# A change to a kernel

A Trainium2 kernel in raw Bass. Each change is traced through the code before it is run; then its result is given, and at the end why.

## The inputs

From the reference program:

~~~python
D_MODEL = 1024
BATCH = 1
SEQ = 256
DEPTH = 2
DEC_BATCH = 1
DEC_SEQ = 32
PAST_LEN = 128
CHUNK = 64
EPS = 1e-6
ROPE_THETA = 10000.0
NEG = -1e30
A_HEADS = 8
A_KV_HEADS = 2
A_GROUP = A_HEADS // A_KV_HEADS
A_HEAD_DIM = 64
WINDOW = 128
WIN_CHUNKS = WINDOW // CHUNK
A_SCALE = A_HEAD_DIM ** -0.5
B_HEADS = 8
B_NOPE = 64
B_ROPE = 32
B_V = 64
B_QK = B_NOPE + B_ROPE
Q_LORA = 256
KV_LORA = 128
B_SCALE = B_QK ** -0.5
Q_BLOCK = 128
MIX_WIDTH = A_HEADS * A_HEAD_DIM + B_HEADS * B_V
S0 = A_HEADS * A_HEAD_DIM
S1 = S0 + A_KV_HEADS * A_HEAD_DIM
S2 = S1 + A_KV_HEADS * A_HEAD_DIM
S3 = S2 + Q_LORA
S4 = S3 + KV_LORA
IN_WIDTH = S4 + B_ROPE
D_FF = 2816
N_EXPERTS = 8
TOP_K = 2
N_DENSE = (DEPTH + 1) // 2
N_MOE = DEPTH // 2
kernel_name = 'hybrid_swa_sink_mla_streaming_step'
~~~

The reference program's inputs, by name, type and shape:

~~~text
x_prompt: float32 [1, 256, 1024]
x_sample: float32 [1, 32, 1024]
cache_swa_k: float32 [2, 1, 128, 2, 64]
cache_swa_v: float32 [2, 1, 128, 2, 64]
cache_mla_ckv: float32 [2, 1, 128, 128]
cache_mla_krope: float32 [2, 1, 128, 32]
ln_attn: float32 [2, 1024]
w_in: float32 [2, 1024, 1184]
a_q_norm: float32 [2, 64]
a_k_norm: float32 [2, 64]
a_sinks: float32 [2, 8]
b_cq_norm: float32 [2, 256]
b_w_uq: float32 [2, 256, 768]
b_ckv_norm: float32 [2, 128]
b_w_ukv: float32 [2, 128, 1024]
b_qn_norm: float32 [2, 64]
b_qr_norm: float32 [2, 32]
b_kn_norm: float32 [2, 64]
b_kr_norm: float32 [2, 32]
w_o: float32 [2, 1024, 1024]
ln_ffn: float32 [2, 1024]
ffn_w_gate: float32 [1, 1024, 2816]
ffn_w_up: float32 [1, 1024, 2816]
ffn_w_down: float32 [1, 2816, 1024]
moe_router: float32 [1, 1024, 8]
moe_w_gate: float32 [1, 8, 1024, 2816]
moe_w_up: float32 [1, 8, 1024, 2816]
moe_w_down: float32 [1, 8, 2816, 1024]
~~~

## The kernel

This version passes the check below. Parts that the changes do not touch are left out, as marked.

~~~python
from contextlib import ExitStack
import concourse.bass as bass
from concourse import mybir
F32 = mybir.dt.float32
F32R = mybir.dt.float32r
I32 = mybir.dt.int32
U32 = mybir.dt.uint32
ALU = mybir.AluOpType
ACT = mybir.ActivationFunctionType
AX_X = mybir.AxisListType.X
P = 128
D = 1024
KD = D // P
SEQ, DEC = 256, 32
TOK = SEQ + DEC
ROWS = [P, P, DEC]
TOFF = [0, P, 2 * P]
CHUNK, WINDOW = 64, 128
HEADS, KVH, HD = 8, 2, 64
GRP = HEADS // KVH
NOPE, ROPE, VD, QK = 64, 32, 64, 96
QL, KL = 256, 128
S0, S1, S2 = HEADS * HD, HEADS * HD + KVH * HD, HEADS * HD + 2 * KVH * HD
S3, S4 = S2 + QL, S2 + QL + KL
IN_W = S4 + ROPE
# ... lines 26 to 28 left out
DEPTH = 2
# ... lines 30 to 32 left out
KOFF = [0, 128, 256, 384]
NKEY = 416
KROWS = [P, P, P, DEC]
KT_OF_TILE = [0, 1, 3]
KEYS_OF = [(0, 1), (0, 2), (2, 4)]
# ... lines 38 to 45 left out
RING = 6
# ... lines 47 to 59 left out
for _name, _w in (("a_q_norm", HD), ("a_k_norm", HD), ("b_cq_norm", QL), ("b_ckv_norm", KL), ("b_qn_norm", NOPE),
                  ("b_qr_norm", ROPE), ("b_kn_norm", NOPE), ("b_kr_norm", ROPE), ("a_sinks", HEADS)):
# ... lines 62 to 69 stand in the diff
TO_STEP = [STEPS - 4, STEPS - 2, STEPS - 1]
DENSE = [(m, i) for i in range(DCH) for m in ("gate", "up")] + [("down", c, g) for c in range(2) for g in range(6)]
def weight_plan():
# ... lines 73 to 81 stand in the diff
    return plan
def expert_plan():
# ... lines 84 to 93 left out
    def put(u, what, c=0):
# ... lines 95 to 106 left out
    return ev
def psum_plan():
# ... lines 109 to 130 stand in the diff
            if d >= 1:
                jobs.append(("ty", l, d - 1))
# ... lines 133 to 141 left out
def build(nc, a, out, consts):
    plan = weight_plan()
    slot_of, ready_at = {}, {}
    fills = [0] * RING
    for n, key in enumerate(plan):
# ... lines 147 to 152 left out
    before = {}
    for n, key in enumerate(plan):
# ... lines 155 to 159 left out
    for n, key in enumerate(plan):
        if key is not None and key not in DENSE:
            tally[n % RING] += 1
            used_at[key] = tally[n % RING]
    EXPERT = expert_plan()
# ... lines 165 to 168 left out
    jobs = {key: n for n, key in enumerate(psum_plan())}
    with ExitStack() as ctx:
        def sb(name, shape, dt=F32):
            return ctx.enter_context(nc.sbuf_tensor(name, shape, dt))
        def sem(name):
            return ctx.enter_context(nc.semaphore(name))
# ... lines 175 to 183 left out
        kc, vc, ckvc, krc = (sb("cache_" + n, [P, DEPTH, w]) for n, w in (("k", KVH * HD), ("v", KVH * HD), ("ckv", KL), ("kr", ROPE)))
        wr = sb("wr", [P, KD, NE])
        yT = sb("yT", [P, 2, 2, TOK])
# ... lines 187 to 200 left out
        XN, HT = 0, 3 * D
        PHASE = HT + KD * TOK
        xn = at("xn", XN, [P, 3, D])
        hT = at("hT", HT, [P, KD, TOK])
# ... lines 205 to 216 left out
        sq = carve("sq", IN_W)
        sqb = carve("sqb", HEADS * QK)
        qa = carve("qa", 2, S0)
        cqn = carve("cqn", 2, QL)
        tmp1 = carve("tmp1", S1)
        tmp2 = carve("tmp2", S1)
        sp_ = carve("sp_", 2, 4, 2 * P)
        pT = carve("pT", 2, 4, 2 * P)
        v_sb = carve("v_sb", 3, KVH * HD)
        ka = carve("ka", 3, KVH * HD)
        ckv = carve("ckv", 3, KL)
        kr = carve("kr", 3, ROPE)
        tmp0 = carve("tmp0", S1)
        rt0 = carve("rt0", ROPE * HEADS)
        rt1 = carve("rt1", ROPE * HEADS)
        rt2 = carve("rt2", ROPE * HEADS)
        st = carve("st", 16)
        sr = carve("sr", 16)
        rs = carve("rs", 16)
        qTa = carve("qTa", GRP, TOK)
        kTa = carve("kTa", NKEY)
        cqT = carve("cqT", 2, TOK)
        ckvT = carve("ckvT", NKEY)
        qkb = carve("qkb", 2, HEADS * QK)
        vb = carve("vb", KEYS, HEADS * VD)
        qTb = carve("qTb", HEADS, TOK)
# ... lines 243 to 248 stand in the diff
        aa = carve("aa", 2, 2, TOK)
        aT_hi = carve("aT_hi", FT, TOK, dt=F32R)
# ... lines 251 to 276 left out
        loaded_x = sem("loaded_x")
        loaded_c = sem("loaded_c")
# ... lines 279 to 284 stand in the diff
        bank_free = [sem(f"bank_free{i}") for i in range(4)]
        ln_done = sem("ln_done")
# ... lines 287 to 292 left out
        squares_z = sem("squares_z")
        mean_z = sem("mean_z")
        root_z = sem("root_z")
        rows_ready = sem("rows_ready")
        squares_i = sem("squares_i")
        mean_i = sem("mean_i")
        root_i = sem("root_i")
        item_ready = sem("item_ready")
# ... lines 301 to 305 left out
        stored = sem("stored")
# ... lines 307 to 333 left out
        def C(name, rows=P):
            at, w = CONST[name]
            return cst[0:rows, at:at + w]
        def G(name, l, rows=P):
            at, w = GAIN[name]
            return gains[0:rows, l, at:at + w]
        def pair(key, rows=P):
            p = jobs[key] % 4
            return ps[0:rows, 2 * p:2 * p + 2, :].rearrange("p a b -> p (a b)")
        def slot(key, n, w):
            s = slot_of[key]
            return ring[:, s, 0:n * w].rearrange("p (n w) -> p n w", n=n)
        def wait_full(eng, key):
            eng.wait_ge(bank_full[jobs[key] % 4], jobs[key] // 4 + 1)
        def wait_out(eng, key):
            eng.wait_ge(bank_free[jobs[key] % 4], jobs[key] // 4 + 1)
        def wait_room(eng, key):
            if jobs[key] >= 4:
                eng.wait_ge(bank_free[jobs[key] % 4], jobs[key] // 4)
        def full(ins, key):
            ins.then_inc(bank_full[jobs[key] % 4], 1)
        def free(ins, key):
            ins.then_inc(bank_free[jobs[key] % 4], 1)
        def norm_no(l, w, t):
            return 3 * (2 * l + w) + t + 1
        def bc(v, n):
            return v.unsqueeze(2).to_broadcast([v.shape[0], v.shape[1], n])
        def bh(v, n):
            return v.unsqueeze(1).to_broadcast([v.shape[0], n, v.shape[1]])
# ... lines 363 to 365 left out
        for n, key in enumerate(DENSE):
# ... lines 367 to 383 left out
        def moe_size(u):
            kind, c, h = EXPERT[u % len(EXPERT)]
            return 4 * WIDTH[c] if kind != "down" else WIDTH[c] // P // 2 * D
        GAINS_IN = 16 * len(GAIN) * DEPTH
        CACHES_IN = 16 * (1 + 4 * DEPTH)
        block = ctx.enter_context(nc.Block())
        @block.sync
        def _(sp):
            for t in range(2):
                sp.dma_start(xres[:, t, :], a["x_prompt"][0, t * P:(t + 1) * P, :]).then_inc(loaded_x, 16)
            sp.dma_start(xres[0:DEC, 2, :], a["x_sample"][0]).then_inc(loaded_x, 16)
            sp.dma_start(cst[:, :], consts).then_inc(loaded_c, 16)
            def source(key):
                kind = key[0]
                if kind == "in":
                    _, l, c, h = key
                    w = a["w_in"][l].rearrange("(k p) n -> p k n", p=P)
# ... lines 401 to 408 stand in the diff
                if kind in ("gate", "up"):
                    w = a["ffn_w_" + kind][0].rearrange("(k p) n -> p k n", p=P)
# ... lines 411 to 414 left out
            def slot_room(key):
                if key in DENSE:
                    sp.wait_ge(lo_ready, DENSE.index(key) + 1)
                else:
                    sp.wait_ge(w_used[slot_of[key]], used_at[key])
            for key in plan:
                if key is None:
                    continue
                if key in before:
# ... lines 424 to 429 stand in the diff
                if kind != "down":
                    n, wd = 4, WIDTH[c]
                    src = a["moe_w_" + kind][0, bass.ds(e, 1)].rearrange("o (k p) n -> p (o k) n", p=P)[:, 4 * h:4 * h + 4, CW * c:CW * c + wd]
                else:
                    n, wd = WIDTH[c] // P // 2, D
                    k0 = 4 * c + n * h
                    src = a["moe_w_down"][0].rearrange("e (k p) n -> p (e k) n", p=P)[:, bass.ds(e * FT + k0, n), :]
                sp.dma_start(ring[:, s, 0:n * wd].rearrange("p (n w) -> p n w", n=n), src).then_inc(w_ready[s], 16)
# ... lines 438 to 440 left out
            def load_expert(j, e):
                after = sp.snap((e + 1) % NE)
                for u in range(RING, len(EXPERT) + RING):
                    sp.wait_ge(lo_ready, j * len(EXPERT) + (ND + u - RING + 1))
# ... lines 445 to 447 left out
            sp.wait_ge(plan_ready, 1)
# ... lines 449 to 454 left out
        def _(pool):
            pool.dma_start(wr[:, :, :], a["moe_router"][0].rearrange("(k p) e -> p k e", p=P)).then_inc(loaded_cache, 16)
            for l in range(DEPTH):
                pool.dma_start(kc[:, l, :], a["cache_swa_k"][l, 0].rearrange("s h d -> s (h d)")).then_inc(loaded_cache, 16)
                pool.dma_start(vc[:, l, :], a["cache_swa_v"][l, 0].rearrange("s h d -> s (h d)")).then_inc(loaded_cache, 16)
                pool.dma_start(ckvc[:, l, :], a["cache_mla_ckv"][l, 0]).then_inc(loaded_cache, 16)
# ... lines 461 to 498 left out
        def _(act):
# ... lines 500 to 512 left out
            def moe_hi_part(j, u, first=False):
                s = u % RING
                if first:
                    act.wait_ge(w_ready[s], 16 * (base_fills[s] + u // RING + 1))
                else:
                    act.wait_ge(w_ready[s], j * (16 * per_expert) + 16 * (base_fills[s] + u // RING + 1))
# ... lines 519 to 523 left out
            def norm(l, w):
                for t in range(3):
# ... lines 526 to 531 left out
                    else:
                        wait_out(act, ("tz", KD - 1))
                    A(xn[0:r, t, :], xres[0:r, t, :], ACT.Square, accum_out=ssx[0:r, t:t + 1]).then_inc(sumsq_x, 1)
                for t in range(3):
                    r = ROWS[t]
                    act.wait_ge(sumsq_x, norm_no(l, w, t))
# ... lines 538 to 574 stand in the diff
                        wait_full(act, ("item", l, i))
                        v = pair(("item", l, i), r)
                        if n:
                            act.wait_ge(mean_i, n)
                        if kind == "q":
                            A(sqb[0:r, 0:512], v[:, 0:512], ACT.Square)
                            A(sqb[0:r, 512:768], v[:, 512:768], ACT.Square).then_inc(squares_i, 1)
# ... lines 582 to 585 left out
                                .then_inc(squares_i, 1)
                        act.wait_ge(mean_i, n + 1)
# ... lines 588 to 594 stand in the diff
                        b = g % 2
                        nk = sum(KROWS[KEYS_OF[t][0]:KEYS_OF[t][1]])
                        act.wait_ge(negmax_ready, len(GROUPS) * l + g + 1)
# ... lines 598 to 603 left out
                    if 1 <= g <= len(GROUPS):
# ... lines 605 to 609 left out
                        dst = pT[:, b].rearrange("p h (k c) -> p h k c", k=2)
                        if t == 0:
                            free(A(dst[:, :, 0, 0:r], v[:, :, 0, 0:r], ACT.Copy), key)
                        elif t == 1:
                            free(A(dst[:, :, :, 0:r], v[:, :, :, 0:r], ACT.Copy), key)
# ... lines 615 to 629 stand in the diff
                        free(A(hT[:, :, TOFF[t]:TOFF[t] + r], v[:, :, 0:r], ACT.Copy), ("to", l, t))
                for d in range(KD):
# ... lines 632 to 635 left out
                    if d == 0:
                        act.wait_ge(stored, 16 * 10 * (l + 1))
# ... lines 638 to 645 left out
                if l == 0:
                    wait_full(act, ("hf", 0, 2))
                    for t in range(3):
                        wait_out(act, ("hf", 0, t))
                        A(hT_hi[:, :, TOFF[t]:TOFF[t] + ROWS[t]], hT[:, :, TOFF[t]:TOFF[t] + ROWS[t]], ACT.Copy).then_inc(tok_hi, 1)
# ... lines 651 to 717 left out
        def _(dve):
            V = nc.vector
            steps = [0]
            def link(ins):
                steps[0] += 1
                ins.then_inc(dve_step, 1)
                dve.wait_ge(dve_step, steps[0])
# ... lines 725 to 737 left out
            def norm(l, w):
                for t in range(3):
# ... lines 740 to 742 left out
                    V.tensor_scalar(xn[0:r, t, :], xres[0:r, t, :], rsx[0:r, t:t + 1], None, ALU.mult).then_inc(xn_ready, 1)
                for t in range(3):
# ... lines 745 to 747 left out
                    c0 = KD * (2 * w + l)
                    v = pair(key).rearrange("p (k c) -> p k c", k=KD)[:, :, 0:r]
                    free(V.tensor_tensor(hT[:, :, TOFF[t]:TOFF[t] + r], v, bc(ln_cols[:, c0:c0 + KD], r), ALU.mult), key)
            def rotate(dst, src, name, l, t, heads, t1, t2, perm=False):
                rc, rsn, w = rot[name]
                r, cls, hw = ROWS[t], min(t, 1), w // 2
                x = src.rearrange("p (h w) -> p h w", h=heads) if len(src.shape) == 2 else src
                u = t1[0:r, 0:heads * w].rearrange("p (h w) -> p h w", h=heads)
                v = t2[0:r, 0:heads * w].rearrange("p (h w) -> p h w", h=heads)
                V.tensor_tensor(u, x, bh(rc[0:r, cls, :], heads), ALU.mult)
                V.tensor_tensor(v[:, :, 0:hw], x[:, :, hw:w], bh(rsn[0:r, cls, 0:hw], heads), ALU.mult)
                link(V.tensor_tensor(v[:, :, hw:w], x[:, :, 0:hw], bh(rsn[0:r, cls, hw:w], heads), ALU.mult))
                if perm:
                    u = u.rearrange("p (g i) w -> p g i w", g=KVH)
                    v = v.rearrange("p (g i) w -> p g i w", g=KVH)
                    dst = dst.rearrange("p (i g w) -> p g i w", g=KVH, i=GRP)
                    for g in range(KVH):
                        ins = V.tensor_tensor(dst[:, g], u[:, g], v[:, g], ALU.add)
                    return ins
                return V.tensor_tensor(dst, u, v, ALU.add)
# ... lines 768 to 805 stand in the diff
                        v = pair(("item", l, i), r)
                        dve.wait_ge(squares_i, n + 1)
                        if kind == "q":
                            s3 = sqb[0:r, :].rearrange("p (h w) -> p h w", h=HEADS)
                            V.reduce_sum(st[0:r, 0:8], s3[:, :, 0:NOPE], AX_X)
                            link(V.reduce_sum(st[0:r, 8:16], s3[:, :, NOPE:QK], AX_X))
# ... lines 812 to 817 stand in the diff
                        nk = sum(KROWS[KEYS_OF[t][0]:KEYS_OF[t][1]])
# ... lines 819 to 823 left out
                        dst = sp_[0:r, b, :, 0:nk]
# ... lines 825 to 831 left out
                        if typ == "a":
                            sink = G("a_sinks", l, r)[:, 4 * hg:4 * hg + 4]
                            link(V.scalar_tensor_tensor(out=mm[0:r, b, :], in0=mx[0:r, b, :], scalar=A_SCALE, in1=sink,
                                                        op0=ALU.mult, op1=ALU.max))
                            V.tensor_scalar(nb[0:r, b, :], mm[0:r, b, :], -1.0, None, ALU.mult)
# ... lines 837 to 869 stand in the diff
                        dve.wait_ge(exp_ready, len(GROUPS) * l + g)
# ... lines 871 to 875 left out
                    if g >= 2:
# ... lines 877 to 880 left out
                        c0 = (typ == "b") * 512 + hg * 256
# ... lines 882 to 1049 left out
        def _(pe):
            mm_ = nc.tensor.matmul
            tr = nc.tensor.transpose
            seen = set()
            def weights(key):
                if key not in seen:
                    seen.add(key)
                    pe.wait_ge(w_ready[slot_of[key]], ready_at[key])
            def used_up(ins, key):
                ins.then_inc(w_used[slot_of[key]], 1)
            pe.wait_ge(loaded_c, 16)
            pe.wait_ge(loaded_ln, 32)
            ident = C("ident")
            tr(ps[:, 0, 0:4 * KD], ln_rows[:, :], ident[0:4 * KD, 0:4 * KD]).then_inc(ln_done, 1)
# ... lines 1064 to 1078 left out
                full(ins, key)
            for l in range(DEPTH):
# ... lines 1081 to 1153 stand in the diff
                        k0 = KOFF[KEYS_OF[t][0]]
# ... lines 1155 to 1161 stand in the diff
                        v = pair(key, r)
                        for h4 in range(4):
# ... lines 1164 to 1170 left out
                    if 1 <= g <= len(GROUPS):
# ... lines 1172 to 1174 left out
                        pe.wait_ge(exp_ready, len(GROUPS) * l + g)
                        wait_room(pe, key)
                        v = pair(key).rearrange("p (h k c) -> p h k c", h=4, k=2)
                        for h4 in range(4):
                            for k, kt in enumerate(range(*KEYS_OF[t])):
# ... lines 1180 to 1196 stand in the diff
                        key = ("o", l, g - 2)
                        wait_out(pe, ("p", l, g - 2))
                        wait_room(pe, key)
                        kts = list(range(*KEYS_OF[t]))
                        for h4 in range(4):
                            for k, kt in enumerate(kts):
# ... lines 1203 to 1208 left out
                                else:
                                    val = v_sb[0:kr_, min(kt, 2), 64 * hg:64 * hg + 64]
# ... lines 1211 to 1218 stand in the diff
                        turn(("to", l, t), xn[:, t, :], ROWS[t])
                for t in range(3):
                    wait_out(pe, ("to", l, t))
                for d in range(KD + 1):
                    if d < KD:
                        key = ("wo", l, d)
                        wait_room(pe, key)
                        for k in range(KD):
                            wk = ("wo", l, d // 4, k // 4)
# ... lines 1228 to 1453 left out
~~~

## The check

Each version is built for the chip and then run in the instruction-level simulator with its race detector on. The run must end, and the outputs must be finite and agree with the reference within bounds. A version can fail by a data race, a semaphore race, a deadlock, NaN or inf, wrong values, a read of memory that it has not written, or a refusal by the build. The simulator fills memory that was never written with NaN and refuses most reads of bytes that still belong to an earlier tile. The race detector takes semaphore waits and drains, with what follows from them, as order. Queue order serves between TensorE's matmuls and transposes, except in the row-tile case below; on another engine it does not order a compute instruction's write after an earlier compute instruction's read, whatever the distance. It also counts as data races, when nothing orders them, two engines on one PSUM bank and 32-partition quadrant, reads included; two matmuls from different row tiles of one tiling mode into one bank and quadrant; and two Pool instructions in which different Q7 cores both read or both write the same 16 partitions, the cores being counted from each operand's start partition. A wait on an engine's compute instruction covers its earlier compute instructions. Most reads of SBUF or PSUM bytes last written under another tensor's name are refused, padding included.

## Change 1, to the kernel above

~~~diff
--- before.py
+++ after.py
@@ -62,8 +62,12 @@
     GAIN[_name] = (_at, _w)
     _at += _w
 GAIN_W = _at
-ITEMS = [("q", 0), ("k", 0), ("q", 1), ("k", 1), ("k", 2), ("q", 2), ("k", 3)]
+ITEMS = [("k", 2), ("k", 0), ("q", 0), ("k", 1), ("q", 1), ("q", 2), ("k", 3)]
 GROUPS = [(typ, t, hg) for typ in "ab" for t in range(3) for hg in range(2)]
+FRONT = [("za", 0), ("zc", 0), ("tc",), ("item", 0),
+         ("za", 1), ("tq", 0), ("zc", 1), ("titem", 0), ("item", 1), ("item", 2),
+         ("za", 2), ("tq", 1), ("titem", 1), ("zc", 2), ("titem", 2), ("item", 3), ("item", 4),
+         ("tq", 2), ("titem", 3), ("titem", 4), ("item", 5), ("item", 6), ("titem", 5), ("titem", 6)]
 STEPS = len(GROUPS) + 2
 NEEDS = {g: [i for i, (kind, t) in enumerate(ITEMS) if (t == tile if kind == "q" else KEYS_OF[tile][0] <= t < KEYS_OF[tile][1])]
          for g, (typ, tile, _) in enumerate(GROUPS) if typ == "b"}
@@ -73,9 +77,9 @@
     plan = []
     for layer in range(DEPTH):
         plan += [("in", layer, c, h) for c in range(2) for h in range(2)] + [("in", layer, 2, 0)]
-        plan += [("uq", layer), ("ukv", layer)]
+        plan += [("uq", layer)]
+        plan += [None] * (-(len(plan) + 4) % RING)
         plan += [("wo", layer, c, h) for c in range(2) for h in range(2)]
-        plan += [None] * (-len(plan) % RING)
         if layer == 0:
             plan += DENSE
             plan += [None] * (-len(plan) % RING)
@@ -109,22 +113,16 @@
     jobs = []
     for l in range(DEPTH):
         jobs += [("h", l, t) for t in range(3)]
-        for t in range(3):
-            jobs += [("za", l, t), ("zc", l, t)]
-        jobs += [("tc", l)] + [("tq", l, t) for t in range(3)]
-        for i in range(STEPS):
-            if i < len(ITEMS):
-                jobs.append(("item", l, i))
-            if i < len(GROUPS):
-                jobs.append(("s", l, i))
-            if 1 <= i <= len(GROUPS):
-                jobs.append(("p", l, i - 1))
-            if 1 <= i <= len(ITEMS):
-                jobs.append(("titem", l, i - 1))
-            if i >= 2:
-                jobs.append(("o", l, i - 2))
-            if i in TO_STEP:
-                jobs.append(("to", l, TO_STEP.index(i)))
+        jobs += [(kind, l, *n) for kind, *n in FRONT]
+        for g in range(STEPS):
+            if g < len(GROUPS):
+                jobs.append(("s", l, g))
+            if 1 <= g <= len(GROUPS):
+                jobs.append(("p", l, g - 1))
+            if g >= 2:
+                jobs.append(("o", l, g - 2))
+            if g in TO_STEP:
+                jobs.append(("to", l, TO_STEP.index(g)))
         for d in range(KD + 1):
             if d < KD:
                 jobs.append(("wo", l, d))
@@ -243,6 +241,7 @@
         kTb = carve("kTb", HEADS, NKEY)
         mx, mm, nb, dsk, es, rsum, den, rden = (carve(n, 2, 4) for n in ("mx", "mm", "nb", "dsk", "es", "rsum", "den", "rden"))
         carve = Carve(PHASE + 2 * SLOT_W * DENSE_PAIRS)
+        w_ukv = yT[:, :, :, :].rearrange("p a b c -> p (a b c)")[:, 0:HEADS * (NOPE + VD)]
         hT_hi = at("hT_hi", XN, [P, KD, TOK], F32R)
         hT_lo = at("hT_lo", HT, [P, KD, TOK], F32R)
         sg = yT
@@ -279,6 +278,7 @@
         loaded_ln = sem("loaded_ln")
         loaded_g = sem("loaded_g")
         loaded_cache = sem("loaded_cache")
+        ukv_ready = sem("ukv_ready")
         w_ready = [sem(f"w_ready{i}") for i in range(RING)]
         w_used = [sem(f"w_used{i}") for i in range(RING)]
         bank_full = [sem(f"bank_full{i}") for i in range(4)]
@@ -401,8 +401,6 @@
                     return (w[:, 4 * h:4 * h + 4, 512 * c:512 * c + 512], 4, 512) if c < 2 else (w[:, :, 1024:IN_W], 8, IN_W - 1024)
                 if kind == "uq":
                     return a["b_w_uq"][key[1]].rearrange("(k p) n -> p k n", p=P), 2, HEADS * QK
-                if kind == "ukv":
-                    return a["b_w_ukv"][key[1]].rearrange("(k p) n -> p k n", p=P), 1, HEADS * (NOPE + VD)
                 if kind == "wo":
                     _, l, c, h = key
                     return a["w_o"][l].rearrange("(k p) n -> p k n", p=P)[:, 4 * h:4 * h + 4, 512 * c:512 * c + 512], 4, 512
@@ -424,6 +422,10 @@
                     slot_room(before[key])
                 src, n, w = source(key)
                 sp.dma_start(slot(key, n, w), src).then_inc(w_ready[slot_of[key]], 16)
+                if key[0] == "uq":
+                    if key[1]:
+                        wait_full(sp, ("tz", KD - 1))
+                    sp.dma_start(w_ukv, a["b_w_ukv"][key[1]]).then_inc(ukv_ready, 16)
             def load_unit(u, e):
                 kind, c, h = EXPERT[u]
                 s = u % RING
@@ -538,37 +540,41 @@
                     A(rtx[0:r, t:t + 1], ssx[0:r, t:t + 1], ACT.Sqrt, bias=C("eps", r), scale=1.0 / D).then_inc(root_x, 1)
             for l in range(DEPTH):
                 norm(l, 0)
-                for t in range(3):
-                    r = ROWS[t]
-                    wait_full(act, ("za", l, t))
-                    za = pair(("za", l, t), r)
-                    n = 3 * l + t
-                    if n:
-                        act.wait_ge(mean_z, n)
-                    if l == 1 and t == 0:
-                        act.wait_ge(stored, 16 * 10)
-                    A(sq[0:r, 0:512], za[:, 0:512], ACT.Square)
-                    A(sq[0:r, 512:S1], za[:, 512:S1], ACT.Square)
-                    A(v_sb[0:r, t, :], za[:, S1:S2], ACT.Copy)
-                    A(sq[0:r, S2:S3], za[:, S2:S3], ACT.Square)
-                    wait_full(act, ("zc", l, t))
-                    A(sq[0:r, S3:IN_W], pair(("zc", l, t), r)[:, 0:IN_W - S3], ACT.Square).then_inc(squares_z, 1)
-                    act.wait_ge(mean_z, n + 1)
-                    A(sr[0:r, 0:13], st[0:r, 0:13], ACT.Sqrt, bias=C("eps", r)).then_inc(root_z, 1)
-                wait_full(act, ("tc", l))
-                pc = pair(("tc", l))
-                A(kTa[:, KOFF[2]:KOFF[2] + P], pc[:, 0:P], ACT.Copy)
-                free(A(ckvT[:, KOFF[2]:KOFF[2] + P], pc[:, P:2 * P], ACT.Copy), ("tc", l))
-                for t in range(3):
-                    r, k0 = ROWS[t], KOFF[KT_OF_TILE[t]]
-                    wait_full(act, ("tq", l, t))
-                    v = pair(("tq", l, t)).rearrange("p (i c) -> p i c", c=P)
-                    A(qTa[:, :, TOFF[t]:TOFF[t] + r], v[:, 0:4, 0:r], ACT.Copy)
-                    A(kTa[:, k0:k0 + r], v[:, 4, 0:r], ACT.Copy)
-                    A(cqT[:, :, TOFF[t]:TOFF[t] + r], v[:, 5:7, 0:r], ACT.Copy)
-                    free(A(ckvT[:, k0:k0 + r], v[:, 7, 0:r], ACT.Copy), ("tq", l, t))
-                for i in range(STEPS):
-                    if i < len(ITEMS):
+                for what, *n_ in FRONT:
+                    if what == "zc":
+                        t, = n_
+                        r = ROWS[t]
+                        wait_full(act, ("za", l, t))
+                        za = pair(("za", l, t), r)
+                        n = 3 * l + t
+                        if n:
+                            act.wait_ge(mean_z, n)
+                        if l == 1 and t == 0:
+                            act.wait_ge(stored, 16 * 10)
+                        A(sq[0:r, 0:512], za[:, 0:512], ACT.Square)
+                        A(sq[0:r, 512:S1], za[:, 512:S1], ACT.Square)
+                        A(v_sb[0:r, t, :], za[:, S1:S2], ACT.Copy)
+                        A(sq[0:r, S2:S3], za[:, S2:S3], ACT.Square)
+                        wait_full(act, ("zc", l, t))
+                        A(sq[0:r, S3:IN_W], pair(("zc", l, t), r)[:, 0:IN_W - S3], ACT.Square).then_inc(squares_z, 1)
+                        act.wait_ge(mean_z, n + 1)
+                        A(sr[0:r, 0:13], st[0:r, 0:13], ACT.Sqrt, bias=C("eps", r)).then_inc(root_z, 1)
+                    elif what == "tc":
+                        wait_full(act, ("tc", l))
+                        pc = pair(("tc", l))
+                        A(kTa[:, KOFF[2]:KOFF[2] + P], pc[:, 0:P], ACT.Copy)
+                        free(A(ckvT[:, KOFF[2]:KOFF[2] + P], pc[:, P:2 * P], ACT.Copy), ("tc", l))
+                    elif what == "tq":
+                        t, = n_
+                        r, k0 = ROWS[t], KOFF[KT_OF_TILE[t]]
+                        wait_full(act, ("tq", l, t))
+                        v = pair(("tq", l, t)).rearrange("p (i c) -> p i c", c=P)
+                        A(qTa[:, :, TOFF[t]:TOFF[t] + r], v[:, 0:4, 0:r], ACT.Copy)
+                        A(kTa[:, k0:k0 + r], v[:, 4, 0:r], ACT.Copy)
+                        A(cqT[:, :, TOFF[t]:TOFF[t] + r], v[:, 5:7, 0:r], ACT.Copy)
+                        free(A(ckvT[:, k0:k0 + r], v[:, 7, 0:r], ACT.Copy), ("tq", l, t))
+                    elif what == "item":
+                        i, = n_
                         kind, t = ITEMS[i]
                         r = ROWS[t] if kind == "q" else KROWS[t]
                         n = len(ITEMS) * l + i
@@ -588,7 +594,15 @@
                         w = 16 if kind == "q" else 8
                         A(sr[0:r, 0:w], st[0:r, 0:w], ACT.Sqrt, bias=C("eps", r),
                           scale=1.0 if kind == "q" else 1.0 / NOPE).then_inc(root_i, 1)
-                    g = i
+                    elif what == "titem":
+                        i, = n_
+                        kind, t = ITEMS[i]
+                        r = ROWS[t] if kind == "q" else KROWS[t]
+                        wait_full(act, ("titem", l, i))
+                        v = pair(("titem", l, i), QK).rearrange("p (h c) -> p h c", h=HEADS)[:, :, 0:r]
+                        dst = qTb[0:QK, :, TOFF[t]:TOFF[t] + r] if kind == "q" else kTb[0:QK, :, KOFF[t]:KOFF[t] + r]
+                        free(A(dst, v, ACT.Copy), ("titem", l, i))
+                for g in range(STEPS):
                     if g < len(GROUPS):
                         typ, t, hg = GROUPS[g]
                         r = ROWS[t]
@@ -615,15 +629,8 @@
                         else:
                             A(dst[:, :, 0, 0:r], v[:, :, 0, 0:r], ACT.Copy)
                             free(A(dst[0:DEC, :, 1, 0:r], v[0:DEC, :, 1, 0:r], ACT.Copy), key)
-                    if 1 <= i <= len(ITEMS):
-                        kind, t = ITEMS[i - 1]
-                        r = ROWS[t] if kind == "q" else KROWS[t]
-                        wait_full(act, ("titem", l, i - 1))
-                        v = pair(("titem", l, i - 1), QK).rearrange("p (h c) -> p h c", h=HEADS)[:, :, 0:r]
-                        dst = qTb[0:QK, :, TOFF[t]:TOFF[t] + r] if kind == "q" else kTb[0:QK, :, KOFF[t]:KOFF[t] + r]
-                        free(A(dst, v, ACT.Copy), ("titem", l, i - 1))
-                    if i in TO_STEP:
-                        t = TO_STEP.index(i)
+                    if g in TO_STEP:
+                        t = TO_STEP.index(g)
                         r = ROWS[t]
                         wait_full(act, ("to", l, t))
                         v = pair(("to", l, t)).rearrange("p (k c) -> p k c", k=KD)
@@ -768,38 +775,38 @@
             for l in range(DEPTH):
                 norm(l, 0)
                 dve.wait_ge(rot_ready, 4 * (l + 1))
-                for t in range(3):
-                    r = ROWS[t]
-                    dve.wait_ge(squares_z, 3 * l + t + 1)
-                    V.reduce_sum(st[0:r, 0:10], sq[0:r, 0:S1].rearrange("p (h w) -> p h w", w=HD), AX_X)
-                    V.reduce_sum(st[0:r, 10:11], sq[0:r, S2:S3], AX_X)
-                    V.reduce_sum(st[0:r, 11:12], sq[0:r, S3:S4], AX_X)
-                    link(V.reduce_sum(st[0:r, 12:13], sq[0:r, S4:IN_W], AX_X))
-                    V.tensor_tensor(st[0:r, 0:13], st[0:r, 0:13], C("inv_a", r), ALU.mult).then_inc(mean_z, 1)
-                    dve.wait_ge(root_z, 3 * l + t + 1)
-                    link(V.reciprocal(rs[0:r, 0:13], sr[0:r, 0:13]))
-                    za, zc = pair(("za", l, t), r), pair(("zc", l, t), r)
-                    if t == 2:
-                        wait_full(dve, ("tq", l, 0))
-                    if t == 0 and l == 1:
-                        dve.wait_ge(stored, 16 * 10)
-                    V.tensor_tensor(tmp0[0:r, :].rearrange("p (h w) -> p h w", w=HD), za[:, 0:S1].rearrange("p (h w) -> p h w", w=HD),
-                                    bc(rs[0:r, 0:10], HD), ALU.mult)
-                    free(V.scalar_tensor_tensor(out=cqn[0:r, t % 2, :], in0=za[:, S2:S3], scalar=rs[0:r, 10:11],
-                                                in1=G("b_cq_norm", l, r), op0=ALU.mult, op1=ALU.mult), ("za", l, t))
-                    V.scalar_tensor_tensor(out=ckv[0:r, t, :], in0=zc[:, 0:KL], scalar=rs[0:r, 11:12],
-                                           in1=G("b_ckv_norm", l, r), op0=ALU.mult, op1=ALU.mult)
-                    free(V.tensor_scalar(rt0[0:r, 0:ROPE], zc[:, KL:KL + ROPE], rs[0:r, 12:13], None, ALU.mult), ("zc", l, t))
-                    wait_out(dve, ("zc", l, t))
-                    rotate(qa[0:r, t % 2, :], tmp0[0:r, 0:S0], "a_q_norm", l, t, HEADS, tmp1, tmp2, perm=True)
-                    rotate(ka[0:r, t, :].rearrange("p (h w) -> p h w", h=KVH), tmp0[0:r, S0:S1], "a_k_norm", l, t, KVH,
-                           tmp1[:, S0:S1], tmp2[:, S0:S1])
-                    rotate(kr[0:r, t, :].rearrange("p (h w) -> p h w", h=1), rt0[0:r, 0:ROPE], "b_kr_norm", l, t, 1,
-                           rt1, rt2).then_inc(rows_ready, 1)
-                dve.wait_ge(rows_ready, 3 * l + 3)
-                for i in range(STEPS):
-                    g = i
-                    if i < len(ITEMS):
+                for what, *n_ in FRONT:
+                    if what == "zc":
+                        t, = n_
+                        r = ROWS[t]
+                        dve.wait_ge(squares_z, 3 * l + t + 1)
+                        V.reduce_sum(st[0:r, 0:10], sq[0:r, 0:S1].rearrange("p (h w) -> p h w", w=HD), AX_X)
+                        V.reduce_sum(st[0:r, 10:11], sq[0:r, S2:S3], AX_X)
+                        V.reduce_sum(st[0:r, 11:12], sq[0:r, S3:S4], AX_X)
+                        link(V.reduce_sum(st[0:r, 12:13], sq[0:r, S4:IN_W], AX_X))
+                        V.tensor_tensor(st[0:r, 0:13], st[0:r, 0:13], C("inv_a", r), ALU.mult).then_inc(mean_z, 1)
+                        dve.wait_ge(root_z, 3 * l + t + 1)
+                        link(V.reciprocal(rs[0:r, 0:13], sr[0:r, 0:13]))
+                        za, zc = pair(("za", l, t), r), pair(("zc", l, t), r)
+                        if t == 2:
+                            wait_full(dve, ("tq", l, 0))
+                        if t == 0 and l == 1:
+                            dve.wait_ge(stored, 16 * 10)
+                        V.tensor_tensor(tmp0[0:r, :].rearrange("p (h w) -> p h w", w=HD), za[:, 0:S1].rearrange("p (h w) -> p h w", w=HD),
+                                        bc(rs[0:r, 0:10], HD), ALU.mult)
+                        free(V.scalar_tensor_tensor(out=cqn[0:r, t % 2, :], in0=za[:, S2:S3], scalar=rs[0:r, 10:11],
+                                                    in1=G("b_cq_norm", l, r), op0=ALU.mult, op1=ALU.mult), ("za", l, t))
+                        V.scalar_tensor_tensor(out=ckv[0:r, t, :], in0=zc[:, 0:KL], scalar=rs[0:r, 11:12],
+                                               in1=G("b_ckv_norm", l, r), op0=ALU.mult, op1=ALU.mult)
+                        free(V.tensor_scalar(rt0[0:r, 0:ROPE], zc[:, KL:KL + ROPE], rs[0:r, 12:13], None, ALU.mult), ("zc", l, t))
+                        wait_out(dve, ("zc", l, t))
+                        rotate(qa[0:r, t % 2, :], tmp0[0:r, 0:S0], "a_q_norm", l, t, HEADS, tmp1, tmp2, perm=True)
+                        rotate(ka[0:r, t, :].rearrange("p (h w) -> p h w", h=KVH), tmp0[0:r, S0:S1], "a_k_norm", l, t, KVH,
+                               tmp1[:, S0:S1], tmp2[:, S0:S1])
+                        rotate(kr[0:r, t, :].rearrange("p (h w) -> p h w", h=1), rt0[0:r, 0:ROPE], "b_kr_norm", l, t, 1,
+                               rt1, rt2).then_inc(rows_ready, 1)
+                    elif what == "item":
+                        i, = n_
                         kind, t = ITEMS[i]
                         r = ROWS[t] if kind == "q" else KROWS[t]
                         n = len(ITEMS) * l + i
@@ -812,6 +819,31 @@
                             V.tensor_tensor(st[0:r, :], st[0:r, :], C("inv_b", r), ALU.mult).then_inc(mean_i, 1)
                         else:
                             V.reduce_sum(st[0:r, 0:8], sqb[0:r, 0:512].rearrange("p (h w) -> p h w", h=HEADS), AX_X).then_inc(mean_i, 1)
+                        dve.wait_ge(root_i, n + 1)
+                        w = 16 if kind == "q" else 8
+                        link(V.reciprocal(rs[0:r, 0:w], sr[0:r, 0:w]))
+                        if i >= 2:
+                            wait_full(dve, ("titem", l, i - 2))
+                        dst = qkb[0:r, i % 2, :].rearrange("p (h w) -> p h w", h=HEADS)
+                        nope = tmp0[0:r, 0:512].rearrange("p (h w) -> p h w", h=HEADS)
+                        if kind == "q":
+                            x = v[:, 0:768].rearrange("p (h w) -> p h w", h=HEADS)
+                            xr = rt0[0:r, :].rearrange("p (h w) -> p h w", h=HEADS)
+                            V.tensor_tensor(nope, x[:, :, 0:NOPE], bc(rs[0:r, 0:8], NOPE), ALU.mult)
+                            free(V.tensor_tensor(xr, x[:, :, NOPE:QK], bc(rs[0:r, 8:16], ROPE), ALU.mult), ("item", l, i))
+                            wait_out(dve, ("item", l, i))
+                            V.tensor_tensor(dst[:, :, 0:NOPE], nope, bh(G("b_qn_norm", l, r), HEADS), ALU.mult)
+                            rotate(dst[:, :, NOPE:QK], rt0[0:r, :], "b_qr_norm", l, t, HEADS, rt1, rt2).then_inc(item_ready, 1)
+                        else:
+                            x = v.rearrange("p (h w) -> p h w", h=HEADS)
+                            free(V.tensor_tensor(nope, x[:, :, 0:NOPE], bc(rs[0:r, 0:8], NOPE), ALU.mult), ("item", l, i))
+                            wait_out(dve, ("item", l, i))
+                            V.tensor_tensor(dst[:, :, 0:NOPE], nope, bh(G("b_kn_norm", l, r), HEADS), ALU.mult)
+                            if t == 2:
+                                dve.wait_ge(loaded_cache, CACHES_IN)
+                            own = krc[:, l, :] if t == 2 else kr[0:r, min(t, 2), :]
+                            V.tensor_copy(dst[:, :, NOPE:QK], bh(own, HEADS)).then_inc(item_ready, 1)
+                for g in range(STEPS):
                     if g < len(GROUPS):
                         typ, t, hg = GROUPS[g]
                         r, b = ROWS[t], g % 2
@@ -837,33 +869,6 @@
                             V.tensor_tensor(dsk[0:r, b, :], sink, mm[0:r, b, :], ALU.subtract).then_inc(negmax_ready, 1)
                         else:
                             V.tensor_scalar(nb[0:r, b, :], mx[0:r, b, :], -B_SCALE, None, ALU.mult).then_inc(negmax_ready, 1)
-                    if i < len(ITEMS):
-                        kind, t = ITEMS[i]
-                        r = ROWS[t] if kind == "q" else KROWS[t]
-                        dve.wait_ge(root_i, n + 1)
-                        w = 16 if kind == "q" else 8
-                        link(V.reciprocal(rs[0:r, 0:w], sr[0:r, 0:w]))
-                        if i >= 2:
-                            wait_full(dve, ("titem", l, i - 2))
-                        dst = qkb[0:r, i % 2, :].rearrange("p (h w) -> p h w", h=HEADS)
-                        nope = tmp0[0:r, 0:512].rearrange("p (h w) -> p h w", h=HEADS)
-                        if kind == "q":
-                            x = v[:, 0:768].rearrange("p (h w) -> p h w", h=HEADS)
-                            xr = rt0[0:r, :].rearrange("p (h w) -> p h w", h=HEADS)
-                            V.tensor_tensor(nope, x[:, :, 0:NOPE], bc(rs[0:r, 0:8], NOPE), ALU.mult)
-                            free(V.tensor_tensor(xr, x[:, :, NOPE:QK], bc(rs[0:r, 8:16], ROPE), ALU.mult), ("item", l, i))
-                            wait_out(dve, ("item", l, i))
-                            V.tensor_tensor(dst[:, :, 0:NOPE], nope, bh(G("b_qn_norm", l, r), HEADS), ALU.mult)
-                            rotate(dst[:, :, NOPE:QK], rt0[0:r, :], "b_qr_norm", l, t, HEADS, rt1, rt2).then_inc(item_ready, 1)
-                        else:
-                            x = v.rearrange("p (h w) -> p h w", h=HEADS)
-                            free(V.tensor_tensor(nope, x[:, :, 0:NOPE], bc(rs[0:r, 0:8], NOPE), ALU.mult), ("item", l, i))
-                            wait_out(dve, ("item", l, i))
-                            V.tensor_tensor(dst[:, :, 0:NOPE], nope, bh(G("b_kn_norm", l, r), HEADS), ALU.mult)
-                            if t == 2:
-                                dve.wait_ge(loaded_cache, CACHES_IN)
-                            own = krc[:, l, :] if t == 2 else kr[0:r, min(t, 2), :]
-                            V.tensor_copy(dst[:, :, NOPE:QK], bh(own, HEADS)).then_inc(item_ready, 1)
                     if 1 <= g <= len(GROUPS):
                         typ, t, hg = GROUPS[g - 1]
                         r, b = ROWS[t], (g - 1) % 2
@@ -1081,73 +1086,96 @@
                 for t in range(3):
                     pe.wait_ge(xn_ready, norm_no(l, 0, t))
                     turn(("h", l, t), xn[:, t, :], ROWS[t])
-                for t in range(3):
-                    r = ROWS[t]
-                    wait_out(pe, ("h", l, t))
-                    key = ("za", l, t)
-                    wait_room(pe, key)
-                    v = pair(key, r)
-                    for c in range(2):
+                for what, *n_ in FRONT:
+                    if what == "za":
+                        t, = n_
+                        r = ROWS[t]
+                        wait_out(pe, ("h", l, t))
+                        key = ("za", l, t)
+                        wait_room(pe, key)
+                        v = pair(key, r)
+                        for c in range(2):
+                            for k in range(KD):
+                                wk = ("in", l, c, k // 4)
+                                weights(wk)
+                                ins = mm_(v[:, 512 * c:512 * c + 512], hT[:, k, TOFF[t]:TOFF[t] + r], slot(wk, 4, 512)[:, k % 4, :],
+                                          start=(k == 0), stop=(k == KD - 1))
+                                if t == 2 and k % 4 == 3 and not (c == 1 and k == KD - 1):
+                                    used_up(ins, wk)
+                        full(ins, key)
+                    elif what == "zc":
+                        t, = n_
+                        r = ROWS[t]
+                        key = ("zc", l, t)
+                        wait_room(pe, key)
+                        wk = ("in", l, 2, 0)
+                        weights(wk)
                         for k in range(KD):
-                            wk = ("in", l, c, k // 4)
-                            weights(wk)
-                            ins = mm_(v[:, 512 * c:512 * c + 512], hT[:, k, TOFF[t]:TOFF[t] + r], slot(wk, 4, 512)[:, k % 4, :],
+                            ins = mm_(pair(key, r)[:, 0:IN_W - S3], hT[:, k, TOFF[t]:TOFF[t] + r], slot(wk, 8, IN_W - S3)[:, k, :],
                                       start=(k == 0), stop=(k == KD - 1))
-                            if t == 2 and k % 4 == 3 and not (c == 1 and k == KD - 1):
-                                used_up(ins, wk)
-                    full(ins, key)
-                    key = ("zc", l, t)
-                    wait_room(pe, key)
-                    wk = ("in", l, 2, 0)
-                    weights(wk)
-                    for k in range(KD):
-                        ins = mm_(pair(key, r)[:, 0:IN_W - S3], hT[:, k, TOFF[t]:TOFF[t] + r], slot(wk, 8, IN_W - S3)[:, k, :],
-                                  start=(k == 0), stop=(k == KD - 1))
-                    full(ins, key)
-                key = ("tc", l)
-                wait_room(pe, key)
-                pe.wait_ge(loaded_cache, CACHES_IN)
-                v = pair(key)
-                tr(v[:, 0:P], kc[:, l, :], ident)
-                ins = tr(v[:, P:2 * P], ckvc[:, l, :], ident)
-                full(ins, key)
-                for t in range(3):
-                    r = ROWS[t]
-                    key = ("tq", l, t)
-                    pe.wait_ge(rows_ready, 3 * l + t + 1)
-                    wait_room(pe, key)
-                    v = pair(key)
-                    for i in range(4):
-                        ins = tr(v[:, i * P:i * P + r], qa[0:r, t % 2, i * P:(i + 1) * P], ident[0:r, 0:r])
-                        if t == 0 and i < 2:
-                            used_up(ins, (("in", l, 1, 1), ("in", l, 2, 0))[i])
-                    tr(v[:, 4 * P:4 * P + r], ka[0:r, t, :], ident[0:r, 0:r])
-                    for i in range(2):
-                        tr(v[:, (5 + i) * P:(5 + i) * P + r], cqn[0:r, t % 2, i * P:(i + 1) * P], ident[0:r, 0:r])
-                    full(tr(v[:, 7 * P:7 * P + r], ckv[0:r, t, :], ident[0:r, 0:r]), key)
-                weights(("uq", l))
-                weights(("ukv", l))
-                wait_out(pe, ("tc", l))
-                for i in range(STEPS):
-                    if i < len(ITEMS):
+                        full(ins, key)
+                    elif what == "tc":
+                        key = ("tc", l)
+                        wait_room(pe, key)
+                        pe.wait_ge(loaded_cache, CACHES_IN)
+                        v = pair(key)
+                        tr(v[:, 0:P], kc[:, l, :], ident)
+                        ins = tr(v[:, P:2 * P], ckvc[:, l, :], ident)
+                        full(ins, key)
+                    elif what == "tq":
+                        t, = n_
+                        r = ROWS[t]
+                        key = ("tq", l, t)
+                        pe.wait_ge(rows_ready, 3 * l + t + 1)
+                        wait_room(pe, key)
+                        v = pair(key)
+                        for i in range(4):
+                            ins = tr(v[:, i * P:i * P + r], qa[0:r, t % 2, i * P:(i + 1) * P], ident[0:r, 0:r])
+                            if t == 1 and i == 0:
+                                used_up(ins, ("in", l, 1, 1))
+                        tr(v[:, 4 * P:4 * P + r], ka[0:r, t, :], ident[0:r, 0:r])
+                        for i in range(2):
+                            tr(v[:, (5 + i) * P:(5 + i) * P + r], cqn[0:r, t % 2, i * P:(i + 1) * P], ident[0:r, 0:r])
+                        full(tr(v[:, 7 * P:7 * P + r], ckv[0:r, t, :], ident[0:r, 0:r]), key)
+                    elif what == "item":
+                        i, = n_
                         kind, t = ITEMS[i]
                         key = ("item", l, i)
-                        if kind == "q" or t != 2:
+                        if kind == "k" and t == 2:
+                            wait_out(pe, ("tc", l))
+                        else:
                             wait_out(pe, ("tq", l, t if kind == "q" else min(t, 2)))
                         wait_room(pe, key)
                         if kind == "q":
+                            weights(("uq", l))
                             r = ROWS[t]
                             for c0, w in ((0, 512), (512, 256)):
                                 for k in range(2):
                                     ins = mm_(pair(key, r)[:, c0:c0 + w], cqT[:, k, TOFF[t]:TOFF[t] + r],
                                               slot(("uq", l), 2, 768)[:, k, c0:c0 + w], start=(k == 0), stop=(k == 1))
                         else:
+                            if i == 0:
+                                pe.wait_ge(ukv_ready, 16 * (l + 1))
                             r = KROWS[t]
                             for c0 in (0, 512):
                                 ins = mm_(pair(key, r)[:, c0:c0 + 512], ckvT[:, KOFF[t]:KOFF[t] + r],
-                                          slot(("ukv", l), 1, 1024)[:, 0, c0:c0 + 512], start=True, stop=True)
+                                          w_ukv[:, c0:c0 + 512], start=True, stop=True)
                         full(ins, key)
-                    g = i
+                    else:
+                        i, = n_
+                        kind, t = ITEMS[i]
+                        r = ROWS[t] if kind == "q" else KROWS[t]
+                        key = ("titem", l, i)
+                        pe.wait_ge(item_ready, len(ITEMS) * l + i + 1)
+                        wait_room(pe, key)
+                        for h in range(HEADS):
+                            ins = tr(pair(key, QK)[:, h * P:h * P + r], qkb[0:r, i % 2, h * QK:(h + 1) * QK], ident[0:r, 0:r])
+                            if i == 2 and h == 0:
+                                used_up(ins, ("in", l, 2, 0))
+                            if i == len(ITEMS) - 1 and h == 0:
+                                used_up(ins, ("uq", l))
+                        full(ins, key)
+                for g in range(STEPS):
                     if g < len(GROUPS):
                         typ, t, hg = GROUPS[g]
                         r = ROWS[t]
@@ -1155,7 +1183,8 @@
                         nk = sum(KROWS[KEYS_OF[t][0]:KEYS_OF[t][1]])
                         key = ("s", l, g)
                         if g == 0:
-                            wait_out(pe, ("tq", l, 2))
+                            for n in range(3):
+                                wait_out(pe, ("tq", l, n))
                         for n in NEEDS.get(g, ()):
                             wait_out(pe, ("titem", l, n))
                         wait_room(pe, key)
@@ -1180,17 +1209,6 @@
                                 kr_ = KROWS[kt]
                                 ins = tr(v[0:kr_, h4, k, 0:r], sp_[0:r, b, h4, P * k:P * k + kr_], ident[0:r, 0:r])
                         full(ins, key)
-                    if 1 <= i <= len(ITEMS):
-                        kind, t = ITEMS[i - 1]
-                        r = ROWS[t] if kind == "q" else KROWS[t]
-                        key = ("titem", l, i - 1)
-                        pe.wait_ge(item_ready, len(ITEMS) * l + i)
-                        wait_room(pe, key)
-                        for h in range(HEADS):
-                            ins = tr(pair(key, QK)[:, h * P:h * P + r], qkb[0:r, (i - 1) % 2, h * QK:(h + 1) * QK], ident[0:r, 0:r])
-                            if i == len(ITEMS) and h < 2:
-                                used_up(ins, (("uq", l), ("ukv", l))[h])
-                        full(ins, key)
                     if g >= 2:
                         typ, t, hg = GROUPS[g - 2]
                         r, b = ROWS[t], (g - 2) % 2
@@ -1211,8 +1229,8 @@
                                 ins = mm_(pair(key, r)[:, 64 * h4:64 * h4 + 64], pT[0:kr_, b, h4, P * k:P * k + r], val,
                                           start=(k == 0), stop=(k == len(kts) - 1))
                         full(ins, key)
-                    if i in TO_STEP:
-                        t = TO_STEP.index(i)
+                    if g in TO_STEP:
+                        t = TO_STEP.index(g)
                         for n, (_, tile, _) in enumerate(GROUPS):
                             if tile == t:
                                 wait_out(pe, ("o", l, n))
~~~

### Trace

1. The diff in order.
 - ITEMS is reordered with k2 first; FRONT lists 24 jobs.
 - The plan drops ukv and pads before wo instead of after it.
 - psum_plan puts FRONT ahead of the s/p/o steps.
 - `w_ukv` is a view of yT, with a new semaphore `ukv_ready`.
 - SP loads w_ukv after uq, in layer 1 behind `wait_full(sp, ("tz", KD - 1))`.
 - ACT and DVE bodies for zc, tc, tq, item and titem move into a FRONT loop. DVE loses its `rows_ready` wait and the interleaving of items with groups.
 - On PE, za, zc, tc, tq, item and titem follow FRONT, some `used_up` calls move, and g == 0 waits for all three tq.

2. Ring plan. Layer 0 has 5 "in" keys and uq, 6 entries. The pad is -(10) % 6 = 2, then 4 wo, so 12. DENSE still starts at 12, a multiple of 6, and layer 1 repeats this. Slots: in 0..4, uq 5, wo 2..5. wo thus replaces in(1,0), in(1,1), in(2,0) and uq. All four are released: in(1,0) at za t=2, in(1,1) at tq t=1, in(2,0) at titem 2, uq at titem 6. In FRONT tq 1 follows za 2, titem 2 follows zc 2, and titem 6 follows item 5, the last q item. Each release therefore follows the last read on the PE queue, whose matmuls complete in order. Each marked transpose carries one increment, apart from `full` on the last transpose. The expert fills' slot waits are in left-out lines; the printed tally is generic by `n % RING`.

3. w_ukv bytes. yT has 2*2*288 = 1152 columns per partition, the view takes 1024, source is [128, 1024] fp32. In layer 0 the DMA writes before the first read, and PE waits `ukv_ready` >= 16 at item 0, a k item. Could layer 1's DMA overwrite yT still in use? The wait is on PE's last tz being full, which covers earlier PE instructions, and the old ACT norm treats the same job as the end of the dense phase. Which lines read yT there is left out; PE output depends on sg reads through aa. Later yT writes follow a full wo job, issued after all k items. The name stays yT, so no foreign-name read arises. The increments 16 and 32 are separated by tz, so no wait can be met by mixed DMAs.

4. PSUM numbering for layer 0: h 0..2, za0 3, zc0 4, tc 5, item0 6, za1 7, tq0 8, zc1 9, titem0 10, item1 11, item2 12, za2 13, tq1 14, titem1 15, zc2 16, titem2 17, item3 18, item4 19, tq2 20, titem3 21, titem4 22, item5 23, item6 24, titem5 25, titem6 26, s0 27. Job n needs job n-4 freed.

5. Does this cycle? za1 needs za0, freed by DVE in zc0 after zc0 is full. item1 needs za1: DVE zc1 waits ACT zc1, which follows ACT tq0, and PE issued tq0 and zc1 earlier. zc2 (16) needs item2 (12): DVE item2 waits titem0 full, job 10, issued. titem2 (17) needs za2 (13), freed in DVE zc2, whose ACT part waits zc2 full, issued just before. titem3 needs DVE item3, which waits titem1. titem4 needs item4, which waits titem2. item5 needs item4 (19), freed before titem4. s0 needs item5 (23), s1 item6, p0 titem5, s2 titem6: all done. Later steps use the old steady rhythm. Layer 1 keeps the same relative distances after its three h jobs. SP in layer 1 blocks at tz having already issued "in" and uq. No cycle appears.

6. Two reads of one bank by ACT and DVE: DVE touches za only after `root_z`, items only after `root_i`, which ACT issues after its PSUM reads as printed (lines 582-585 are partly left out, and end in `squares_i`). The removed interleaving does not alter that handshake.

7. Shared scratch now alternates zc and item. st: DVE zc1 rewrites it after item0's `root_i` wait, which covers ACT's read. sr: ACT rewrites it after `mean_z` n+1, which DVE raises after item0's reciprocal. rs: item0's readers precede `wait_out(dve, ("item", l, i))`, and zc's precede `wait_out(dve, ("zc", l, t))`. sq and sqb are guarded by `mean_z` n and `mean_i` n.

8. DVE write after its own read, which the queue does not order. tmp0 is read by item0's gain multiply and rewritten in zc1. Between them stands `link(V.reduce_sum(st[0:r, 12:13]...` with its wait, covering earlier DVE work. The other direction, zc to item, has `link(V.reciprocal(rs...`. The same links cover rt0, rt1, rt2. The removed `rows_ready` wait also guarded kr: item1 (k0), item3 (k1), item6 (k3) read tiles 0, 1, 2 written by zc0, zc1, zc2, each earlier with a link between.

9. Double buffers. qa and cqn slot t % 2: zc2 waits tq0 full before writing slot 0. qkb slot i % 2 waits titem i-2. Layer changes are covered through squares that depend on later PE work.

10. Groups 0..6 no longer have item links between them on DVE. mm[b] at group g was last read at g-2; the earlier step's `exp_ready` wait follows ACT's wait on `negmax_ready`, hence those reads. rden rewritten in step g after an o read in step g-1: type a has `link(V.scalar_tensor_tensor(out=mm...` between. Type b's links are partly left out, but steps 7 to 11 of the old code already ran that body without items.

11. PE operands. kTa columns 256..383 come from tc, awaited at item 0. Tiles qTa and kTa: g == 0 waits all three tq. v_sb is written by ACT ahead of tq2's copies, covered. vb and kTb are covered by NEEDS, recomputed from ITEMS: tile 2 gives items 0, 5, 6. za t waits only `("h", l, t)`, which is the only hT part it reads.

12. Weighing. The riskiest new access is the layer 1 DMA into yT, closed by `wait_full(sp, ("tz", KD - 1))`. Next is tmp0 and rs reuse between zc and item, closed by the links and `wait_out`. The residue is left-out code that touches yT or the ring's final slots. The forecast is a pass.

Verdict before the run: it passes the check (chance of passing: 86 in 100).

### Result

The version passed the check.

## Why change 1 passed

A near version deadlocked:

~~~text
DeadlockException: Deadlock detected!
simulate(): machine quiescent with 32 timeline(s) still parked — deadlock:
  core 0 I-138: parked on SemWait { wait: SyncWait { sync_type: semaphore, id: 111, ant_name: Some("w_used0"), wait_mode: sem_ge_imm, wait_value: Some(1), wait_reg: None }, receive_overhead_ns: 0 }
  core 0 I-1991: parked on SemWait { wait: SyncWait { sync_type: semaphore, id: 136, ant_name: Some("squares_i"), wait_mode: sem_ge_imm, wait_value: Some(1), wait_reg: None }, receive_overhead_ns: 7 }
[cut]
~~~

From that version to this one (the hunks that bear on the fault; 3 others are left out):

~~~diff
--- before.py
+++ after.py
@@ -78,7 +78,7 @@
     for layer in range(DEPTH):
         plan += [("in", layer, c, h) for c in range(2) for h in range(2)] + [("in", layer, 2, 0)]
-        plan += [("uq", layer), ("ukv", layer)]
+        plan += [("uq", layer)]
+        plan += [None] * (-(len(plan) + 4) % RING)
         plan += [("wo", layer, c, h) for c in range(2) for h in range(2)]
-        plan += [None] * (-len(plan) % RING)
         if layer == 0:
             plan += DENSE
@@ -242,4 +242,5 @@
         mx, mm, nb, dsk, es, rsum, den, rden = (carve(n, 2, 4) for n in ("mx", "mm", "nb", "dsk", "es", "rsum", "den", "rden"))
         carve = Carve(PHASE + 2 * SLOT_W * DENSE_PAIRS)
+        w_ukv = yT[:, :, :, :].rearrange("p a b c -> p (a b c)")[:, 0:HEADS * (NOPE + VD)]
         hT_hi = at("hT_hi", XN, [P, KD, TOK], F32R)
         hT_lo = at("hT_lo", HT, [P, KD, TOK], F32R)
@@ -423,4 +423,8 @@
                 src, n, w = source(key)
                 sp.dma_start(slot(key, n, w), src).then_inc(w_ready[slot_of[key]], 16)
+                if key[0] == "uq":
+                    if key[1]:
+                        wait_full(sp, ("tz", KD - 1))
+                    sp.dma_start(w_ukv, a["b_w_ukv"][key[1]]).then_inc(ukv_ready, 16)
             def load_unit(u, e):
                 kind, c, h = EXPERT[u]
@@ -1151,9 +1155,10 @@
                                               slot(("uq", l), 2, 768)[:, k, c0:c0 + w], start=(k == 0), stop=(k == 1))
                         else:
-                            weights(("ukv", l))
+                            if i == 0:
+                                pe.wait_ge(ukv_ready, 16 * (l + 1))
                             r = KROWS[t]
                             for c0 in (0, 512):
                                 ins = mm_(pair(key, r)[:, c0:c0 + 512], ckvT[:, KOFF[t]:KOFF[t] + r],
-                                          slot(("ukv", l), 1, 1024)[:, 0, c0:c0 + 512], start=True, stop=True)
+                                          w_ukv[:, c0:c0 + 512], start=True, stop=True)
                         full(ins, key)
                     else:
~~~

The risky place is the early k item. `FRONT` puts `("item", 0)` before `("za", 2)`, and in layer 0 `("in", 0, 0, 0)` is released only in the za branch, under `t == 2 and k % 4 == 3`.

In the near version the five "in" keys and uq fill slots 0 to 5, so ukv is entry 6, slot 0. SP must wait for that release before loading it, while PE at item 0 waits in `weights(("ukv", l))`, ahead of za 2 on its queue. The message fits: `w_used0` is parked at 1, and `squares_i` at 1 is the item 0 wait of `dve.wait_ge(squares_i, n + 1)`, since no item matmul reached ACT. PE's park is cut from the message, so its place is inferred.

Here ukv takes no slot. In layer 0 `sp.dma_start(w_ukv, ...)` follows uq, the sixth first fill, so no slot wait precedes it, and `pe.wait_ge(ukv_ready, 16 * (l + 1))` can be met. In layer 1, `wait_full(sp, ("tz", KD - 1))` guards the reuse of yT; no run of a version without it is shown. The wo keys fall in slots 2 to 5, so they wait on later releases that PE can reach. The kernel before the change ran every za before any item, which protected its ukv slot. The rule, that a wait must not depend on a release queued behind it, comes from the code, and the two printed waits agree with it.

On a chip. No chip run of this version is shown, and a pass in the simulator leaves that open.

The trace in hindsight. The forecast was right. Steps 2, 3 and 5 carry the result: recounted, the pad is 2, wo takes slots 2 to 5, `FRONT` has 24 jobs and s0 is job 27. Step 5 traced PSUM room but never asked whether item 0's weight could arrive before za 2 released slot 0; the needed fact lay only implicitly in step 2's six entries and step 3's ordering. Step 3 on yT's readers and later writers, step 6 on ACT's PSUM reads and step 10 on type b links rested partly on left-out lines. The pass settles those doubts for the simulator's check only.

To carry over. When jobs are moved ahead of others that share a weight ring, check for each moved job that the slot its weight needs does not depend on a release queued behind that job on the consuming queue.
